# A change to a kernel

A Trainium2 kernel in raw Bass. Each change is traced through the code before it is run; then its result is given, and at the end why.

## The inputs

From the reference program:

~~~python
D_MODEL = 1024
BATCH = 1
SEQ = 512
DEPTH = 1
CHUNK = 64
EPS = 1e-6
ATT_HEADS = 16
ATT_KV_HEADS = 2
HEAD_DIM = 64
ATT_GROUP = ATT_HEADS // ATT_KV_HEADS
ATT_WIDTH = ATT_HEADS * HEAD_DIM
KV_WIDTH = ATT_KV_HEADS * HEAD_DIM
WINDOW = 128
WINDOW_CHUNKS = WINDOW // CHUNK
KEY_BLOCK = (WINDOW_CHUNKS + 1) * CHUNK
ROPE_DIM = HEAD_DIM // 4
ROPE_THETA = 500000.0
SG_BLOCK = 128
SG_GROUPS = 8
SG_WIDTH = 1024
SG_GROUP_WIDTH = SG_WIDTH // SG_GROUPS
N_BRANCHES = 2
IN_SIZES = [ATT_WIDTH, KV_WIDTH, KV_WIDTH, ATT_WIDTH,
            SG_WIDTH, SG_WIDTH, SG_WIDTH,
            N_BRANCHES * D_MODEL]
IN_WIDTH = int(sum(IN_SIZES))
IN_SPLITS = [int(s) for s in np.cumsum(IN_SIZES)[:-1]]
N_META = 16
D_MIX = D_MODEL
D_POOL = D_MIX // 4
POOL_WINDOWS = (2, 4, 8, 16)
POOL_GROUPS = len(POOL_WINDOWS)
POOL_GW = D_POOL // POOL_GROUPS
D_CONV = D_MIX // 4
CONV_K = 31
D_RNN = D_MIX - D_POOL - D_CONV
RG_HEADS = 8
RG_HD = D_RNN // RG_HEADS
RG_CONV_K = 4
RG_C = 8.0
def setup_inputs(seed=0):
    out = dict(first_inputs(seed))
    for name, value in second_inputs(seed + 1).items():
        if name != "x":
            out[name + "_2"] = value
    return out
def setup_inputs(seed=0):
    import zlib
    import numpy as np
    out = dict(_drawn_inputs(seed))
    spreads = {}
    factors = {'b_merge': 23.925,
     'att_sinks': 48.332,
     'sg_ln_g': 8.0,
     'sg_ln_b': 40.453,
     'convb_dw_b_2': 5.869,
     'convb_ln_g_2': 3.67,
     'convb_ln_b_2': 8.0,
     'rg_b_a_2': 62.499,
     'rg_b_x_2': 42.084,
     'sg_b': 3.02}
    for name, (base, spread) in spreads.items():
        noise = np.random.default_rng([zlib.crc32(name.encode()), seed]).standard_normal(out[name].shape)
        drawn = base * np.exp(spread * noise) if base else spread * noise
        out[name] = __import__('jax').numpy.asarray(drawn.astype(out[name].dtype))
    for name, factor in factors.items():
        out[name] = (out[name] * factor).astype(out[name].dtype)
    return out
~~~

## The kernel

This version passes the check below. Parts that the changes do not touch are left out, as marked.

~~~python
import concourse.bass as bass
from concourse import mybir
from contextlib import ExitStack
F32 = mybir.dt.float32
R32 = mybir.dt.float32r
ALU = mybir.AluOpType
ACT = mybir.ActivationFunctionType
AX = mybir.AxisListType
D = 1024
S = 512
NM = 16
SM = S + NM
# ... lines 13 to 21 left out
    def done(self, name, key=None, by=1):
        kind = self.kind(name)
        if kind not in self.sems:
            self.sems[kind] = self.new_sem("s_" + kind)
        self.count[kind] = self.count.get(kind, 0) + by
        self.value[name, key] = self.count[kind]
        return self.sems[kind], by
class Waits:
    def __init__(self, engine, book):
        self.engine, self.book, self.passed = engine, book, {}
    def wait_ge(self, name, key=None):
        kind = self.book.kind(name)
        value = self.book.value[name, key] if key is not None else self.book.count[kind]
        if self.passed.get(kind, 0) < value:
            self.passed[kind] = value
            self.engine.wait_ge(self.book.sems[kind], value)
# ... lines 38 to 44 left out
    def wait_ge(self, name, key=None):
        pass
# ... lines 47 to 82 left out
J_IN2, J_CG, J_OUT2, J_UP = 82, 92, 96, 104
# ... lines 84 to 90 left out
def build(nc, t):
    with ExitStack() as ctx:
# ... lines 93 to 95 left out
        Fm = sb("Fm", [128, 3, 4224])
# ... lines 97 to 102 left out
        ident = sb("ident", [128, 128])
# ... lines 104 to 109 left out
        with ExitStack() as first:
# ... lines 111 to 113 left out
            F3f = first.enter_context(nc.sbuf_tensor("F3", [128, 4096], F32))[:]
# ... lines 115 to 121 left out
        ps = ctx.enter_context(nc.psum_tensor("ps", [128, 8, 512], F32))
        def f(ap):
            return ap.bitcast(F32)
        F1f, F2f, F4f = (Fm[:, i, 0:4096] for i in range(3))
        F1, F2, F3, F4 = (F.rearrange("p (k n) -> p k n", k=8) for F in (F1f, F2f, F3f, F4f))
# ... lines 127 to 136 left out
        xn = F1f.rearrange("p (t c) -> p t c", t=4)
        rows = [F3f[:, 128 * i:128 * i + 128] for i in range(3)]
        rope = F4f[:, 0:1024].rearrange("p (c n) -> p c n", c=2)
# ... lines 140 to 200 left out
        pl = A14[:, 3208:4264].rearrange("p (c n) -> p c n", c=2)
        cg = A14[:, 4264:6312].rearrange("p (c n) -> p c n", c=4)
        sgt = A14[:, 6312:7368].rearrange("p (c n) -> p c n", c=2)
        cv = A14[:, 7368:8392].rearrange("p (c n) -> p c n", c=2)
        B4 = Fm[:, 2, :]
        xc = B4[:, 0:2112].rearrange("p (c n) -> p c n", c=4)
        w_set = [[B4[:, 2112 + 528 * i:2640 + 528 * i] for i in range(3)],
                 [B4[:, 3696:4224], P[:, 0:528], P[:, 528:1056]]]
        Hhf, Hlf = (h[:, 2:8].rearrange("p k n -> p (k n)") for h in (Hh, Hl))
        gin = [(Hhf[:, SM * c:SM * c + SM], Hlf[:, SM * c:SM * c + SM]) for c in range(4)]
        p_on, p_r = sm[:, 104:105], (sm[:, 105:106], sm[:, 106:107])
        side_sum = (tmp[:, 0, 0:512], tmp[:, 1, 0:512])
        pool_buf = (tmp[:, 5], tmp[:, 6])
        def at_cg(c):
            return ps[:, c, :] if c < 3 else cg[:, c]
        tmpf = tmp[:].rearrange("p i n -> p (i n)")
# ... lines 217 to 222 stand in the diff
        x_parts = [tuple(by4(a[:, c:c + 1024]) for c in (o, o + 1024))
                   for a, o in ((Hl_flat, 0), (Hl_flat, 2048), (x_part, 0))]
        x_sum = by4(tmpf[:, 2048:3072])
        x_sum7 = by4(x_sum_7[:])
        quarters = {(0, 0): F2f[:, 0:2048], (1, 0): F2f[:, 2048:4096], (0, 1): w12_w22[:, 0:2048],
                    (1, 1): tmpf[:, 0:2048]}
        w_sum3 = [by2(P[:, 1024:2048]), by2(w12_w22[:, 2048:3072])]
        acc = [by2(F4f[:, 1024 * i:1024 * i + 1024]) for i in range(4)]
        acc_of = {P11: 0, P_7: 1, P_5: 2, P_6: 3}
        kept = {P11: acc[3], P_7: acc[1], P12: by2(x_sum_7[:]), P_5: by2(P[:, 1024:2048])}
        less = {P11: acc[0], P_7: acc[2]}
        gl = P[:, 0:1024]
        R3, R4 = sm[:, 176:180], sm[:, 180:184]
        ssq, inverse = sm[:, 146:154], sm[:, 154:158]
        blocks, tiles = weight_blocks()
        n_tiles = len(tiles)
# ... lines 239 to 256 left out
        def turn_of(j):
            m = j - J_UP - 8
            return m - 2 if j >= down_tile(3, P_4, 0) else m
        def w_place(part, j):
# ... lines 261 to 263 left out
            elif m >= 0 and m % 5 < 2:
                w = w_more[:, m % 5, part]
            else:
                w = (whi, wlo)[part][:, (j if m < 0 else J_UP + 6 + m % 5) % 3].rearrange("p k n -> p (k n)")
# ... lines 268 to 280 left out
        def up_tile(part, n):
            return J_UP + 22 * part + n
        def down_tile(part, n, h):
            return J_UP + 22 * part + 8 + 2 * n + h
# ... lines 285 to 299 left out
        def y_half(rows, cols):
            return Y[:, rows, cols]
        def y_row(r, c0, n):
            return Y[:, r // 2, c0 // 512, r % 2, c0 % 512:c0 % 512 + n]
        def slot(u):
            return tmp[:, u % 7, 0:512]
        U_Q, U_ZA, U_PV, U_GATE, U_GS, U_SGO, U_META = 2, 10, 18, 34, 42, 50, 58
# ... lines 307 to 317 left out
        def sync_program(e, w):
            def load_block(blk):
                nm, r0, c0, kk, per = blocks[blk]
                src = t[nm][0][r0:r0 + 128 * kk, c0:c0 + 1024 // kk * per].rearrange("(k p) n -> p k n", p=128)
                if blk >= 2:
                    w.wait_ge("lo", last_tile(blk - 2))
                e.dma_start(raw_block(blk), src).then_inc(*b.done(f"raw_in{blk % 2}", blk, 16))
            def load_first(h):
                nm, r0, c0, _, _ = blocks[0]
                src = t[nm][0][r0 + 512 * h:r0 + 512 * h + 512, c0:c0 + 256].rearrange("(k p) n -> p k n", p=128)
                e.dma_start(raw_block(0)[:, 4 * h:4 * h + 4], src).then_inc(*b.done(f"first_in{h}", 0, 16))
# ... lines 329 to 343 left out
            for nm in ("final_g", "mix_norm_g_2", "mlp_norm_g_2", "final_norm_g_2", "b_merge", None, "pool_scale_2",
# ... lines 345 to 349 left out
                src = t[nm] if len(t[nm].shape) == 1 else t[nm][0]
                n = src.shape[0] // 128
                e.dma_start(rows[1][at_row:at_row + n], src.rearrange("(k p) -> k p", p=128)).then_inc(
# ... lines 353 to 374 left out
            for a, nm in enumerate(("rg_w_a_2", "rg_w_x_2")):
                for h in range(2):
                    src = t[nm][0].rearrange("(c h) i j -> h i c j", h=2)[h]
                    e.dma_start(wab[64 * h:64 * h + 64, a, :, 64 * h:64 * h + 64], src).then_inc(
                        *b.done("small_in", (a, h), 16))
            for h in range(2):
                src = t["pool_w_2"][0].rearrange("(c h) i j -> h i c j", h=2)[h]
                e.dma_start(wpl[64 * h:64 * h + 64, :, 64 * h:64 * h + 64], src).then_inc(
# ... lines 383 to 390 left out
            def load_quarter(part, q, r):
                src = t["w_down_2"][0][1024 * part + 512 * q:1024 * part + 512 * q + 512, 512 * r:512 * r + 512]
                e.dma_start(by4(quarters[q, r]), src.rearrange("(k p) n -> p k n", p=128)).then_inc(
                    *b.done(f"quarter{q}{r}_in", part, 16))
            def load_7(part):
                for h in range(2):
                    r0 = 1024 * part + 256 * h
                    src = t["w_down_2"][0][r0:r0 + 256, 512:1024]
                    e.dma_start(w_sum3[h], src.rearrange("(k p) n -> p k n", p=128)).then_inc(
                        *b.done("quarter7_in", (part, h), 16))
            for part in range(4):
# ... lines 402 to 415 left out
                    w.wait_ge(*low_ready(down_tile(part - 1, P_7, 0)))
                    w.wait_ge(*low_ready(down_tile(part - 1, P_7, 1)))
                    load_7(part)
                    w.wait_ge(*low_ready(down_tile(part - 1, P12, 0)))
                    w.wait_ge(*low_ready(down_tile(part - 1, P12, 1)))
                    w.wait_ge("w_sum_v", (part - 1, P_4, 1))
                    load_quarter(part, 1, 0)
                    w.wait_ge(*low_ready(down_tile(part - 1, P_3, 0)))
                    w.wait_ge(*low_ready(down_tile(part - 1, P_3, 1)))
                    load_quarter(part, 1, 1)
                    w.wait_ge(*low_ready(down_tile(part - 1, P_4, 1)))
                    load_quarter(part, 0, 1)
                load_block(up + 2)
                load_block(up + 3)
                if part == 0:
                    w.wait_ge("mlp_mean", 0)
# ... lines 432 to 437 stand in the diff
                e.dma_start(out_v[:, r, c0:c1], Z[:, r, c0:c1]).then_inc(*b.done("stored", (by, r), 16))
            w.wait_ge("stored", "all")
        def tensor_program(e, w):
            def product(j, groups, xh, xl, x_ready, ks=range(8), free=(), start=True, stop=True, tail=0, between={}):
                w.wait_ge("hi", j)
                kk = blocks[tiles[j][0]][3]
                ks = list(ks)
                order = []
                for part in (ks[:len(ks) - tail], ks[len(ks) - tail:]):
                    order += [(k, w_hi, x) for k in part for x in (xh, xl)] + [(k, w_lo, xh) for k in part]
                for g, banks in enumerate(groups):
                    for ev in free[g:g + 1]:
                        w.wait_ge(*ev)
                    for n, (k, of, x) in enumerate(order):
                        if (g, n) in between:
                            between[g, n]()
                        w.wait_ge(*x_ready(k))
                        if of is w_lo:
                            w.wait_ge("lo", j)
                        for bk, c0, c1 in banks:
                            mm = e.matmul(ps[:, bk, 0:c1 - c0], of(j)[:, k % kk, 128 * g:128 * g + 128], x[:, k, c0:c1],
                                          start=(start and n == 0), stop=(stop and n == len(order) - 1))
                    mm.then_inc(*b.done("products", (j, g)))
            def by_rows(js, xh, xl, x_ready, banks, free, after=None):
                for i, j in enumerate(js):
# ... lines 463 to 467 left out
                    for n, r in turns:
                        k, of, x = order[n]
                        w.wait_ge(*x_ready(k))
                        if of is w_lo:
# ... lines 472 to 474 left out
                        mm = e.matmul(ps[:, banks[r], :], x[:, k, 128 * r:128 * r + 128], of(j)[:, k % 2],
                                      start=(i == 0 and n == 0), stop=(i == 3 and n == 5))
                        if n == 5 and (i == 3 or r == 3):
                            mm.then_inc(*b.done("products", (j, r)))
                    if after is not None:
                        after(i)
            def turn(bk, k):
                for i in range(4):
                    mm = e.transpose(ps[:, bk, 128 * i:128 * i + 128], xn[:, i, 128 * k:128 * k + 128], ident[:])
# ... lines 484 to 504 left out
            e.transpose(ps[:, 3, 0:8], rows[0][0:8], ident[0:8, 0:8]).then_inc(*b.done("gn_turned", 0))
            x_turn(0)
            x_turn(1)
            def first_run(ks, of, xs):
                for i, k, x in [(i, k, x) for k in ks for x in xs for i in (1, 0)]:
                    if of is w_lo:
                        w.wait_ge("lo", ("first", i, k // 2))
                    elif k < 4:
# ... lines 513 to 516 left out
                    last = of is w_lo and k == 7
                    mm = e.matmul(ps[:, i, :], of(i)[:, k], x[:, k], start=(k == 0 and of is w_hi and x is Hh), stop=last)
                    if last:
                        mm.then_inc(*b.done("products", (i, 0)))
# ... lines 521 to 532 left out
            def h_product(j, bk, free, between={}):
                product(j, [[(bk, 0, 512)]], Hh, Hl, lambda k: ("x_low", k), free=free, between=between)
            for j in range(J_Q, J_ZA):
                h_product(j, j % 3, [("drained", j - 3)] if j >= 3 else [],
                          {(0, 6): lambda: spread(3, "row")} if j == 2 else {})
                if j == 3:
                    w.wait_ge("drained", 1)
                    for i in range(4):
                        mm = e.transpose(ps[:, 6, 128 * i:128 * i + 128], slot(1)[:, 128 * i:128 * i + 128], ident[:])
                    mm.then_inc(*b.done("v_turned", 0))
                if j == 6:
                    w.wait_ge("vec_in", ("cw", 1))
                    w.wait_ge("rotated", 2)
                    e.transpose(ps[:, 6, 0:104], rows[1][0:104], ident[0:104, 0:104])
                    e.transpose(ps[:, 6, 128:190], rows[2][0:62], ident[0:62, 0:62]).then_inc(*b.done("vec_turned", 0))
            w.wait_ge("meta_in", 0)
            w.wait_ge("rotated", 7)
            for k in range(8):
                e.transpose(ps[:, 7, 16 * k:16 * k + 16], mt[:, 128 * k:128 * k + 128], ident[0:16, 0:16])
# ... lines 552 to 574 left out
            def probs_turn(i):
# ... lines 576 to 584 left out
                for n, (h, k) in enumerate(pieces):
                    for part in range(2):
                        mm = e.transpose(ps4[:, 6 if n < whole else 7, part, h], Pf[:, u, part, h, 128 * k:128 * k + 128],
                                         ident[:])
# ... lines 589 to 624 left out
            def sg_weights():
                w.wait_ge("sg_in", 3)
                w.wait_ge("sg_v", (1, 2))
                for g in range(8):
                    mm = e.transpose(ps[:, 6 + g // 4, 128 * (g % 4):128 * (g % 4) + 128], wraw[:, 128 * g:128 * g + 128],
                                     ident[:])
                mm.then_inc(*b.done("sg_w_turned", 0))
            def sg_mix(i, h):
# ... lines 633 to 637 left out
                for g in range(4 * h, 4 * h + 4):
                    c = slice(128 * g, 128 * g + 128)
                    bk, o = 6 + g % 4 // 2, 256 * (g % 2)
                    e.matmul(ps[:, bk, o:o + 256], vnh[:, c], wt[:, g].rearrange("p s i -> p (s i)"), start=True,
                             stop=False)
                    mm = e.matmul(ps[:, bk, o:o + 128], vnl[:, c], wt[:, g, 0], start=False, stop=True)
# ... lines 644 to 661 left out
            def x_again(k):
                bk = 4 + k % 2
                w.wait_ge("x_again_in", 0)
                w.wait_ge(*(("x_again_set", k - 2) if k >= 2 else ("sg_v", (k, 0))))
                for i in range(4):
                    mm = e.transpose(ps[:, bk, 128 * i:128 * i + 128], xn2[:, i, 128 * k:128 * k + 128], ident[:])
# ... lines 668 to 719 left out
            def conv_mix():
# ... lines 721 to 723 left out
                for m in range(2):
                    n = 0
                    for c in range(2):
                        for of, x in ((ph, Hh), (ph, Hl), (pll, Hh)):
                            n += 1
                            mm = e.matmul(ps[:, 4 + m, :], of[:, c, 128 * m:128 * m + 128], x[:, 2 + c], start=(n == 1),
# ... lines 730 to 754 left out
            four = [[(bk, 0, 512)] for bk in range(4)]
            for h in range(2):
                j = J_OUT2 + 3 * h
                banks = four if h else [[(bk, 0, 512)] for bk in X1_BANKS]
                free = [("x1_kept", 0), ("x1_kept", 1), ("cg_low", 2), ("drained", 95)] if h else [
                    ("cg_low", 0), ("cg_low", 1), ("pool_out_low", 0), ("pool_out_low", 1)]
                product(j, banks, Hh, Hl, y2_ready, (0, 1), free=free, stop=False)
                for g in range(2):
                    between = {}
                    if h:
                        between = {(1, 2): conv_mix} if g else {
                            (0, 0): lambda: conv_sums(0), (0, 2): lambda: conv_sums(1), (1, 4): conv_spreads}
                    product(j + 1 + g, banks[2 * g:2 * g + 2], Hh, Hl, y2_ready, range(4, 8), start=False, stop=(h == 0),
                            tail=0 if h or g else 1, between=between)
            product(102, four, Hh, Hl, y2_ready, (2, 3), start=False)
            product(103, four, Hh, Hl, y2_ready, (2, 3), free=[("x1_late", 4 + m) for m in range(4)])
            def mlp_sums():
                w.wait_ge("mlp_ones", 0)
                w.wait_ge("mlp_sums_low", 0)
# ... lines 774 to 789 stand in the diff
                w.wait_ge("a_high", (part, n))
                turns = [(h, low, r) for h in range(2) for low in range(2) for r in range(2)]
                if (part, n) == (3, P_3):
                    turns.sort(key=lambda turn: turn[2])
                for h, low, r in turns:
                    j = down_tile(part, n, h)
                    w.wait_ge("hi", j)
                    ks = (2 * h, 2 * h + 1)
                    fresh = not (kept and part)
                    if h == 0 and low == 0 and fresh:
                        w.wait_ge(*down_free(part, n, r))
                    for k, x in ([(k, xh) for k in ks] if low else [(k, x) for x in (xh, xl) for k in ks]):
                        if x is xl:
                            w.wait_ge("a_low", (part, n))
                        if low:
                            w.wait_ge(*low_ready(j))
                        of = w_lo if low else w_hi
                        first = h == 0 and low == 0 and k == 0 and x is xh
                        last = h == 1 and low == 1 and k == 3
                        mm = e.matmul(ps[:, down_bank(part, n, r), :], x[:, k, 128 * r:128 * r + 128], of(j)[:, k % 2],
                                      start=(first and fresh), stop=(last and not (kept and part < 3)))
                    if low and (h or r):
# ... lines 812 to 818 stand in the diff
                    return "drained", up_tile(part, (4 if n == P11 else 6) + r)
                last = {P12: P11, P_5: P_7, P_6: P12}[n]
                return ("kept", (last, r)) if part == 3 else ("down_out", (part, last, r))
            for part in range(4):
                for n in range(8):
                    if part == 0:
                        free = (("conv_low", n) if n < 2 else ("x1_late", n) if n < 4 else ("x1_late", n - 4) if n < 6
                                else ("drained", up_tile(0, n - 4)))
                    else:
                        free = (("down_out", (part - 1, P_5 if n < 2 else P_6, n % 2)) if n < 4 else
                                ("drained", up_tile(part, n - 4)))
                    product(up_tile(part, n), [[(up_bank(part, n), 0, 512)]], A8h, A8l, lambda k: ("u3_low", k), MLP_ORDER,
# ... lines 831 to 839 stand in the diff
            w.wait_ge("a_low", (3, P_4))
            order = [(k, w_hi, x) for k in range(4) for x in (xh, xl)] + [(k, w_lo, xh) for k in range(4)]
            for r, c0, c1, bk in ((0, 0, 512, 6), (1, 0, 256, 7), (1, 256, 512, down_bank(3, P_5, 0))):
                if bk < 4:
                    w.wait_ge("kept", (P_5, 0))
                for m, (k, of, x) in enumerate(order):
                    j = down_tile(3, P_4, k // 2)
                    w.wait_ge("hi", j)
                    if of is w_lo:
                        w.wait_ge(*low_ready(j))
                    mm = e.matmul(ps[:, bk, 0:c1 - c0], x[:, k, 128 * r:128 * r + 128], of(j)[:, k % 2, c0:c1],
                                  start=(m == 0 and bk < 4), stop=(m == 11))
                mm.then_inc(*b.done("last_products", (2 + r, c0 // 256)))
        def scalar_program(e, w):
            def copy(out, src, scale=1.0):
                return e.activation(out, src, ACT.Copy, scale=scale)
            def cast(j):
                blk, i = tiles[j]
                if blk is not None:
                    w.wait_ge(f"raw_in{blk % 2}", blk)
                else:
                    part, n, h = i
                    if n in (P11, P12, P_3):
                        w.wait_ge(f"quarter{int(n != P11)}{int(n == P_3)}_in", part)
                    else:
                        by_dve = n == P_4 or (n, h) == (P_6, 1)
                        w.wait_ge(*(("w_sum_v", (part, n, h)) if by_dve else (w_sum_name(n, h), (part, n))))
                m = turn_of(j)
                before = j - 3 if m < 2 else j - 5 if m == j - J_UP - 8 else j - 7
# ... lines 869 to 875 stand in the diff
                copy(w_hi(j), raw_tile(j)).then_inc(*b.done("hi", j))
            def x_high(k):
                w.wait_ge("gn_set", 0)
                w.wait_ge("x_turned", k)
                copy(Hh[:, k], ps[:, 4 + k % 4, :], g_n[:, k:k + 1]).then_inc(*b.done("x_high", k))
            def first_high(i):
                w.wait_ge("first_in1", 0)
                copy(whi[:, i, 4:8], raw_block(0)[:, 4:8, 128 * i:128 * i + 128]).then_inc(*b.done("hi", i))
            def identity(key):
                copy(id_r, ident[:]).then_inc(*b.done("id_set", key))
            def table(fn):
                e.activation(sm[:, 107:108], ones[:, 0:1], fn)
            e.dma_start(ident[:], t["c_ident"]).then_inc(*b.done("ident_in", 0, 16))
            e.dma_start(rows[0][0:8], t["norm_g"][0].rearrange("(k p) -> k p", p=128)).then_inc(*b.done("gn_in", 0, 16))
            w.wait_ge("ones_set", 0)
            e.activation(sm[:, 25:26], ones[:, 0:1], ACT.Sqrt)
# ... lines 892 to 900 left out
            def q_high(k):
                j, e2 = k // 2, k % 2
                w.wait_ge("rotated", k + 1)
                for part in range(2):
                    o, y = 64 * part, q_at(part)[:, j, :, e2]
                    src = slot(U_Q + k)[o:o + 64].rearrange("p (n c) -> p n c", n=8)
                    copy(y[o:o + 64], src).then_inc(*b.done("q_high", (k, part)))
            def v_copies(n):
                o, dst, tg = v_pieces[n]
                w.wait_ge("v_low", 0)
                for i, d in enumerate((0, 64)):
                    copy(dst[d:d + 64], f(vv[o:o + 64])[:, *tg]).then_inc(*b.done("v_copied", 2 * n + i))
            def k_high(g):
                o, x = 64 * g, 64 - 64 * g
                w.wait_ge("rotated", 0)
                copy(kdh[o:o + 64, g], slot(0)[o:o + 64]).then_inc(*b.done("k_high", g))
                w.wait_ge("k_high", g)
                copy(kdh[x:x + 64, g], f(kdh[o:o + 64, g])).then_inc(*b.done("k_copied", (g, "high")))
                w.wait_ge("k_low", g)
                copy(kdl[x:x + 64, g], f(kdl[o:o + 64, g])).then_inc(*b.done("k_copied", g))
# ... lines 921 to 967 left out
            def probs_high(i):
# ... lines 969 to 971 left out
                if i < 4:
                    copy(pth4[:, 0, :, 1], ps4[:, 6, :, 1]).then_inc(*b.done("probs_high", (i, 0)))
                    copy(pth4[:, 1, :, 0], ps4[:, 7, :, 0]).then_inc(*b.done("probs_high", (i, 1)))
                else:
                    copy(pth[:, 0], ps[:, 6, :]).then_inc(*b.done("probs_high", (i, 0)))
                    copy(pth[:, 1], ps[:, 7, :]).then_inc(*b.done("probs_high", (i, 1)))
            def half_moved(i):
                w.wait_ge("values", i)
                w.wait_ge(*slot_free(U_PV + i))
                copy(slot(U_PV + i)[0:64], ps[64:128, 3, :]).then_inc(*b.done("half_moved", i))
# ... lines 982 to 993 left out
            def att_high(n):
                w.wait_ge("att_out", 15)
                copy(A8h[:, n], F2[:, n]).then_inc(*b.done("att_high", n))
            def sg_values(h):
                w.wait_ge("row_factor", 0)
                for r, bk in enumerate(((4, 1, 2, 0), (5, 6, 7, 3))[h]):
                    w.wait_ge("products", (J_V + 4 * h + 3, r))
                    e.activation(vt[:, r, 512 * h:512 * h + 512], ps[:, bk, :], ACT.Gelu,
# ... lines 1002 to 1025 left out
            def vn_high(i):
# ... lines 1027 to 1029 left out
                copy(vnh, vn).then_inc(*b.done("vn_high", i))
# ... lines 1031 to 1052 left out
            for n in range(8):
                cast(60 + n)
                if n == 2:
                    w.wait_ge("small_in", "all")
                    w.wait_ge("sg_products", (3, 1))
                    copy(sh, smallw).then_inc(*b.done("small_high", 0))
                w.wait_ge("drained", J_GS + n)
                w.wait_ge("vn_scaled", 3)
                e.activation(F3[:, n], slot(U_GS + n), ACT.Sigmoid, bias=bm[:, 8 + n:9 + n]).then_inc(
                    *b.done("gs_gate", n))
                w.wait_ge("gated", 3)
                w.wait_ge("products", (J_GS - 1, 0))
                copy(A8h[:, n], F4[:, n]).then_inc(*b.done("sg_high", n))
            def x_again(k):
                w.wait_ge("x_again_turned", k)
                w.wait_ge("sg_low", k)
                copy(F4[:, k], ps[:, 4 + k % 2, :]).then_inc(*b.done("x_again_set", k))
# ... lines 1070 to 1072 left out
            for n in range(8):
# ... lines 1074 to 1077 left out
                w.wait_ge("products", (J_SGO - 1, 0))
                copy(Hh[:, n], F1[:, n]).then_inc(*b.done("y_high", n))
            w.wait_ge("meta_scaled", 0)
            w.wait_ge("products", (J_WO - 1, 0))
            tm = slot(U_META)[:, 0:128].rearrange("p (k n) -> p k n", k=8)
            copy(AMh[:, :, 0:16], tm).then_inc(*b.done("meta_high", 0))
            for n in range(8):
# ... lines 1085 to 1089 left out
                e.activation(sq[n % 2] if n else sq[2], F3[:, n], ACT.Square).then_inc(*b.done("square", n))
            def side(c, k):
# ... lines 1092 to 1097 left out
                copy(dst, ub[:, c, k:k + 512], cw[:, c, k:k + 1]).then_inc(*b.done("side", (c, k)))
# ... lines 1099 to 1110 left out
            def xc_high(c):
                w.wait_ge("xc_set", c)
                copy(gin[c][0], xc[:, c]).then_inc(*b.done("xc_high", c))
# ... lines 1114 to 1140 left out
            def pool_high(c):
                w.wait_ge("pool_mixed", c)
                copy(Hh[:, c], pl[:, c, 16:SM]).then_inc(*b.done("pool_high", c))
            def pool_out(c):
                w.wait_ge("pool_products", c)
                copy(Hh[:, c], ps[:, 4 + c, :], psc[:, c:c + 1]).then_inc(*b.done("pool_out_high", c))
# ... lines 1147 to 1149 left out
            def cg_high(c):
                w.wait_ge("cg_times", c)
                copy(Hh[:, 4 + c], at_cg(c)).then_inc(*b.done("cg_high", c))
            def x1_keep(m):
                w.wait_ge("products", (J_OUT2 + 1 + m // 2, m % 2))
                w.wait_ge("rec_root", m)
                copy(cxp[:, m, 0:512], ps[:, X1_BANKS[m], :]).then_inc(*b.done("x1_kept", m))
# ... lines 1157 to 1164 left out
            copy(R1s, ps[:, 7, :]).then_inc(*b.done("r1_set", 0))
# ... lines 1166 to 1251 left out
            for c in range(2):
                w.wait_ge("conv_silu", c)
                copy(Hh[:, 2 + c], cv[:, c]).then_inc(*b.done("conv_in_high", c))
            cast(103)
            w.wait_ge("conv_products", 1)
            for m in range(2):
                copy(Hh[:, 2 + m], ps[:, 4 + m, :]).then_inc(*b.done("conv_high", m))
            def u3_high(m):
                w.wait_ge("x1_late", m)
                w.wait_ge("products", (J_OUT2 - 1, 0))
                copy(A8h[:, m], F3[:, m], g_u[:, m:m + 1]).then_inc(*b.done("u3_high", m))
            cast(104)
            for m in range(4, 8):
                u3_high(m)
            cast(105)
            for m in range(4):
                u3_high(m)
            def mlp_square(n):
                m = MLP_ORDER[n]
                w.wait_ge("x1_late", m)
                w.wait_ge("scanned", 3)
# ... lines 1273 to 1283 stand in the diff
                else:
                    w.wait_ge("x_sum", (part, n))
                if (part, n) > (0, 2):
                    before = 7 * part + n - 3
                    w.wait_ge("products", (down_tile(before // 7, before % 7, 1), 1))
                else:
                    w.wait_ge("products", (J_UP - 1, 3))
                copy(x_slot(part, n)[0], x_operand(n)).then_inc(*b.done("a_high", (part, n)))
            cast(106)
            w.wait_ge("products", (J_UP - 1, 3))
            copy(ones_r, ones[:]).then_inc(*b.done("mlp_ones", 0))
            for n in range(4):
                mlp_square(n)
            cast(107)
            for n in range(4, 8):
                mlp_square(n)
            w.wait_ge("mlp_sum", 7)
            copy(sums_h, sq[2]).then_inc(*b.done("mlp_sums_high", 0))
            cast(108)
            w.wait_ge("mlp_inverse", 0)
            e.activation(RB, RB, ACT.Sqrt).then_inc(*b.done("mlp_factor", 0))
            def act_square(part, n):
                w.wait_ge("drained", up_tile(part, n))
                e.activation(X[:, n], X[:, n], ACT.Square).then_inc(*b.done("act_set", (part, n)))
            def keep(n):
                for r in range(2):
                    bank = ps[:, down_bank(3, n, r), :]
                    w.wait_ge("products", (down_tile(3, n, 1), r))
                    w.wait_ge("vector_step", "spread")
                    if n in less:
                        copy(less[n][:, r], bank, -1.0).then_inc(*b.done("less", (n, r)))
                    copy(kept[n][:, r], bank).then_inc(*b.done("kept", (n, r)))
# ... lines 1316 to 1324 stand in the diff
                    a_high(0, n - 5)
            cast(down_tile(0, P11, 0))
            act_square(0, 5)
            cast(down_tile(0, P11, 1))
            act_square(0, 6)
            for h in range(2):
                cast(down_tile(0, P_7, h))
            for part in range(4):
                if part:
                    for n in range(8):
                        cast(up_tile(part, n) + 4)
                        if n:
                            act_square(part, n - 1)
                        if n in (4, 5):
                            a_high(part, n - 4)
                        if (part, n) == (3, 6):
# ... lines 1341 to 1368 left out
            def scale(r, c0):
                w.wait_ge("final_factor", 0 if r < 2 else r)
                w.wait_ge("times_g" if r < 2 else "times_g_by_pool", r)
                copy(Z[:, r, c0:1024], Z[:, r, c0:1024], R4[:, r:r + 1]).then_inc(*b.done("scaled_scalar", r))
# ... lines 1373 to 1394 left out
        def vector_program(e, w):
            def step():
                return b.done("vector_step")
            def low(out, src, high):
                return e.tensor_tensor(out, src, f(high), ALU.subtract)
            def scaled(out, bk, R, j):
                e.tensor_tensor(out, ps[:, bk, :], R, ALU.mult).then_inc(*b.done("drained", j))
# ... lines 1402 to 1447 left out
            def rotate(n, j, bk, u):
# ... lines 1449 to 1451 left out
                w.wait_ge("products", (j, 0))
                e.stream_shuffle(ps[:, pb, :], ps[:, bk, :], SWAPPED).then_inc(*b.done("swapped", n))
# ... lines 1454 to 1456 left out
                scaled(out, bk, rope[:, 0, :], j)
# ... lines 1458 to 1463 left out
            def q_low(k):
                j, e2 = k // 2, k % 2
                for part in range(2):
                    o, x, y = 64 * part, 64 - 64 * part, q_at(part)[:, j, :, e2]
                    src = slot(U_Q + k)[o:o + 64].rearrange("p (n c) -> p n c", n=8)
                    w.wait_ge("q_high", (k, part))
                    low(y[x:x + 64], src, y[o:o + 64]).then_inc(*b.done("q_low", k if part else (k, 0)))
# ... lines 1471 to 1475 left out
            w.wait_ge("products", (1, 0))
# ... lines 1477 to 1507 left out
            e.tensor_scalar(md, ident[0:16, 0:16], mss, None, ALU.mult).then_inc(*b.done("meta_diag", 0))
# ... lines 1509 to 1514 left out
            for k in range(8):
                j = J_ZA + k
                w.wait_ge("products", (j, 0))
# ... lines 1518 to 1523 left out
            for o in range(2):
                src = by_head[64 * o:64 * o + 64, :, o].broadcast_to([64, 4, 2, 2])
                e.tensor_copy(sinks4[64 * o:64 * o + 64], src).then_inc(*b.done("sinks_set", o))
# ... lines 1527 to 1541 left out
            def values(i):
# ... lines 1543 to 1548 left out
                for part in (1, 0):
                    o = 64 * part
                    src = ps[o:o + 64, 3, 256 * part:256 * part + 256].rearrange("p (t e n) -> p t e n", t=2, e=2)
# ... lines 1552 to 1554 left out
                    e.tensor_tensor(dst, src, dst, ALU.mult).then_inc(*b.done("att_out", (i, 0) if part else i))
# ... lines 1556 to 1584 left out
            for j in range(J_U, J_V):
                k = j - J_U
                w.wait_ge("products", (j, 0))
# ... lines 1588 to 1608 left out
            def gate_scaled(n):
                j = J_GATE + 4 * (n // 2) + n % 2 if n < 8 else J_GS + n - 8
                w.wait_ge("products", (j, 0))
                w.wait_ge(*slot_free(U_GATE + n))
                scaled(slot(U_GATE + n), ROTATING[(j - J_GATE) % 4], RB, j)
            def att_gated(n):
                j = J_GATE + 4 * (n // 2) + 2 + n % 2
                w.wait_ge("products", (j, 0))
# ... lines 1617 to 1717 left out
            for n in range(8):
                j = J_SGO + n
                w.wait_ge("products", (j, 0))
                w.wait_ge("gs_gate", n)
                w.wait_ge(*slot_free(U_SGO + n))
                scaled(slot(U_SGO + n), ROTATING[n % 4], F3[:, n], j)
# ... lines 1724 to 1736 left out
            for n in range(8):
                j = J_WO + n
                w.wait_ge("products", (j, 0))
                w.wait_ge("x_again_set", n)
                e.tensor_tensor(F3[:, n], ps[:, ROTATING[n % 4], :], F4[:, n], ALU.add).then_inc(*b.done("drained", j))
                w.wait_ge("drained", j)
                e.tensor_scalar(AMh[:, n, 16:SM], F3[:, n], fm[:, n:n + 1], None, ALU.mult).then_inc(*step())
                w.wait_ge("vector_step")
                e.scalar_tensor_tensor(AMl[:, n, 16:SM], F3[:, n], fm[:, n:n + 1], f(AMh[:, n, 16:SM]), ALU.mult,
# ... lines 1746 to 1781 left out
            def pair_scaled(out, j):
                b0, b1 = pair_banks(j)
                w.wait_ge("products", (j, 0))
# ... lines 1785 to 1789 left out
            def conv_input(c):
                b0, b1 = pair_banks(VALUE2[c])
                w.wait_ge("products", (VALUE2[c], 0))
# ... lines 1793 to 1795 left out
            def rescale(n):
                w.wait_ge("r1_set", 0)
                e.scalar_tensor_tensor(F3[:, n], F3[:, n], g_f[:, n:n + 1], ps[:, 7, :], ALU.mult, ALU.mult).then_inc(
                    *b.done("rescaled", n))
            def rescale_late(n):
                w.wait_ge("r1_set", 0)
                e.scalar_tensor_tensor(F3[:, n], F3[:, n], g_f[:, n:n + 1], R1s, ALU.mult, ALU.mult).then_inc(
# ... lines 1803 to 1831 left out
            def pool_mix(c):
                bufs = pool_buf
                src, lo = pl[:, c], 1
# ... lines 1835 to 1837 left out
                for n, d in enumerate(steps):
# ... lines 1839 to 1841 left out
                    if d == steps[-1]:
                        e.scalar_tensor_tensor(dst[:, 16:SM], src[:, 16 - d:SM - d], p_on, src[:, 16:SM], ALU.mult,
                                               ALU.add).then_inc(*step())
                    else:
                        e.tensor_tensor(dst[:, lo:SM], src[:, lo:SM], src[:, lo - d:SM - d], ALU.add).then_inc(*step())
                    src, lo = dst, lo + 2 * d
                w.wait_ge("vector_step")
                e.scalar_tensor_tensor(pl[:, c, 16:SM], src[:, 16:SM], p_r[c], pl[:, c, 16:SM], ALU.mult,
# ... lines 1850 to 1857 left out
            def cg_scaled(c):
                j = J_CG + c
                w.wait_ge("products", (j, 0))
# ... lines 1861 to 1938 left out
            def x1_add(m):
                w.wait_ge("x1_kept", m)
                e.tensor_tensor(F3[:, m], F3[:, m], cxp[:, m, 0:512], ALU.add).then_inc(*b.done("x1_added", m))
# ... lines 1942 to 1983 left out
            def x1_late(m):
                w.wait_ge("products", (102 + (m < 4), m % 4))
                w.wait_ge(*(("rescaled", m) if m >= 4 else ("x1_added", m)))
                e.tensor_tensor(F3[:, m], ps[:, m % 4, :], F3[:, m], ALU.add).then_inc(*b.done("x1_late", m))
            def u3_low(m):
                w.wait_ge("u3_high", m)
                e.scalar_tensor_tensor(A8l[:, m], F3[:, m], g_u[:, m:m + 1], f(A8h[:, m]), ALU.mult,
                                       ALU.subtract).then_inc(*b.done("u3_low", m))
            for m in (4, 0):
                x1_late(m)
                x1_late(m + 1)
                u3_low(m)
                x1_late(m + 2)
                u3_low(m + 1)
                x1_late(m + 3)
# ... lines 1999 to 2001 left out
                w.wait_ge("mlp_square", n)
                if n > 1:
                    w.wait_ge("mlp_sum", n - 1)
                e.tensor_tensor(sq[2], sq[2], sq[n % 2], ALU.add).then_inc(*b.done("mlp_sum", n))
            w.wait_ge("mlp_sums_high", 0)
            low(sums_l, sq[2], sums_h).then_inc(*b.done("mlp_sums_low", 0))
            w.wait_ge("mlp_row_sums", 0)
            e.tensor_scalar(RB, ps[:, 6, :], 1.0 / D, EPS, ALU.mult, ALU.add).then_inc(*b.done("mlp_mean", 0))
            w.wait_ge("mlp_mean", 0)
            e.reciprocal(RB, RB).then_inc(*b.done("mlp_inverse", 0))
            def act(part, n):
                j = up_tile(part, n)
                if n == 0:
                    w.wait_ge(*(("a_low", (part - 1, P_4)) if part else ("products", (J_UP - 1, 3))))
                w.wait_ge("products", (j, 0))
# ... lines 2017 to 2022 stand in the diff
                w.wait_ge("act_set", (part, 3 if n == P_7 else 7))
                if old is not None:
                    w.wait_ge("a_low", (part, old))
                elif part:
                    w.wait_ge("a_low", (part - 1, P_3))
                e.tensor_tensor(x_operand(n), one, other, ALU.subtract).then_inc(*b.done("x_sum", (part, n)))
            def a_low(part, n):
                w.wait_ge("a_high", (part, n))
                low(x_slot(part, n)[1], x_operand(n), x_slot(part, n)[0]).then_inc(*b.done("a_low", (part, n)))
            def w_sum(part, n, h):
                q, r, old = (1, 1, P_5) if n == P_6 else (1, 0, P_6)
                w.wait_ge(f"quarter{q}{r}_in", part)
                w.wait_ge(*low_ready(down_tile(part, old, h)))
                e.tensor_tensor(quarter(0, 1, h), quarter(0, 1, h), quarter(q, r, h), ALU.add).then_inc(
                    *b.done("w_sum_v", (part, n, h)))
            def w_low(part, i):
                j = down_tile(part, 0, 0) + i
                w.wait_ge("hi", j)
                low(w_lo(j), raw_tile(j), w_hi(j)).then_inc(*b.done("w_low", j))
            def add(y, x, op=ALU.add):
                e.tensor_tensor(y, y, x, op).then_inc(*step())
                w.wait_ge("vector_step")
            def out(part, n):
                for r in range(2):
                    bank = ps[:, down_bank(part, n, r), :]
                    y = y_half(0, 0)[:, r] if n == P12 else acc[acc_of[n]][:, r]
                    w.wait_ge("products", (down_tile(part, n, 1), r))
                    signal = b.done("down_out", (part, n, r))
# ... lines 2051 to 2057 stand in the diff
                w.wait_ge("shared_in", P_5)
                for r in range(2):
                    w.wait_ge("products", (down_tile(3, P_6, 1), r))
                    e.tensor_tensor(acc[3][:, r], ps[:, down_bank(3, P_6, r), :], less[P11][:, r], ALU.add).then_inc(
                        *b.done("down_out", (3, P_6, r)))
            spread_sums = ((acc[3], acc[0], ALU.subtract), (y_half(0, 0), acc[0], ALU.add), (acc[2], acc[3], ALU.add),
                           (y_half(0, 1), acc[2], ALU.add), (y_half(1, 1), acc[2], ALU.add),
                           (y_half(1, 1), acc[1], ALU.add), (y_half(1, 0), acc[1], ALU.subtract),
                           (y_half(1, 0), acc[3], ALU.subtract))
            for part in range(4):
                for n in range(8):
                    act(part, n)
                    if part == 3 and n < 6:
                        w.wait_ge("down_out", (2, P_6, 1))
                        for k in {0: (0, 1), 1: (2, 3)}.get(n, (n + 2,)):
                            add(*spread_sums[k])
# ... lines 2074 to 2079 stand in the diff
                    if n == 5:
                        a_low(part, P_7)
                    if n == 6:
                        for i in (0, 1, 2, 3) if part < 3 else (0, 1, 2, 3, 10, 11):
                            w_low(part, i)
                x_sums(part, P_5)
                w_low(part, 4)
                a_low(part, P12)
                w_low(part, 5)
                if part < 3:
                    out(part, P11)
                w_low(part, 6)
                a_low(part, P_5)
                x_sums(part, P_6)
                if part < 3:
                    out(part, P_7)
# ... lines 2096 to 2124 left out
            def last_add(r, i, bk, c0, n):
                y = y_row(r, c0, n)
                w.wait_ge(*(("products", (down_tile(3, P_3, 1), r)) if r < 2 else ("last_products", (r, i))))
                e.tensor_tensor(y, ps[:, bk, 0:n], y, ALU.add).then_inc(*b.done("last_added", (r, i)))
# ... lines 2129 to 2156 left out
            w.wait_ge("down_out", (3, P_6, 1))
# ... lines 2158 to 2181 left out
        def gpsimd_program(e, w):
# ... lines 2183 to 2225 left out
            def w_sum(part, n, h):
# ... lines 2227 to 2229 left out
                elif n == P_5:
# ... lines 2231 to 2234 left out
                src = t["w_down_2"][0][r0:r0 + 256, c0:c0 + 512].rearrange("(k p) n -> p k n", p=128)
                e.dma_start(w_sum3[h] if n == P_7 else quarter(0, 1, h), src, accum_op=ALU.add).then_inc(
# ... lines 2237 to 2290 left out
            def add_to(name, y, src, n, after=None):
# ... lines 2292 to 2295 left out
                e.dma_start(y, src, accum_op=ALU.add).then_inc(*b.done(name, n, 16))
# ... lines 2297 to 2305 left out
            w.wait_ge("down_out", (3, P_6, 1))
# ... lines 2307 to 2372 left out
~~~

## The check

Each version is built for the chip and then run in the instruction-level simulator with its race detector on. The run must end, and the outputs must be finite and agree with the reference within bounds. A version can fail by a data race, a semaphore race, a deadlock, NaN or inf, wrong values, a read of memory that it has not written, or a refusal by the build. The simulator fills memory that was never written with NaN and refuses most reads of bytes that still belong to an earlier tile.

## Change 1, to the kernel above

~~~diff
--- before.py
+++ after.py
@@ -217,6 +217,8 @@
         ones_r, sums_h, sums_l = Ah[:, 4096:4224], x_part[:, 0:512], x_part[:, 512:1024]
         Z = X[:].rearrange("p k n -> p (k n)").rearrange("p (t c) -> p t c", t=4)
         Y = F1f.rearrange("p (r c t n) -> p r c t n", r=2, c=2, t=2)
+        Y_pieces = F1f.rearrange("p (x c f) -> p x c f", c=4, f=32)
+        turned = F4f.rearrange("p (i x f) -> p i x f", i=4, f=32)
         Hl_flat = Hl[:].rearrange("p k n -> p (k n)")
         by4 = lambda ap: ap.rearrange("p (k n) -> p k n", k=4)
         by2 = lambda ap: ap.rearrange("p (k n) -> p k n", k=2)
@@ -432,6 +434,11 @@
                     load_7(0)
                     row = t["final_norm_g_2"].rearrange("(a n) -> a n", a=1).broadcast_to([128, 1024])
                     e.dma_start(gl, row).then_inc(*b.done("final_g_in", 0, 16))
+                    w.wait_ge("residual_blocks", 7)
+                    for c in range(4):
+                        for i in range(4):
+                            e.dma_start(Y_pieces[32 * i:32 * i + 32, :, c], turned[32 * c:32 * c + 32, i]).then_inc(
+                                *b.done("residual_in", (c, i), 16))
             for by, r, c0, c1 in (("vector", 0, 0, 512), ("scalar", 0, 512, 1024), ("scalar", 1, 512, 1024), ("vector", 1, 0, 512),
                                   ("scalar", 2, 512, 1024), ("vector", 2, 0, 512), ("vector", 3, 0, 512)):
                 w.wait_ge("scaled_" + by, r)
@@ -774,16 +781,6 @@
                 for n, x in enumerate((sums_h, sums_l)):
                     mm = e.matmul(ps[:, 6, :], ones_r, x, start=(n == 0), stop=(n == 1))
                 mm.then_inc(*b.done("mlp_row_sums", 0))
-            def residual(n):
-                bk = 7 - n % 2
-                if n > 1:
-                    w.wait_ge("residual_set", n - 2)
-                elif n == 1:
-                    w.wait_ge("mlp_mean", 0)
-                w.wait_ge("x1_late", n)
-                for i in range(4):
-                    mm = e.transpose(ps[:, bk, 128 * i:128 * i + 128], F3[:, n, 128 * i:128 * i + 128], ident[:])
-                mm.then_inc(*b.done("residual_turned", n))
             def down(part, n):
                 xh, xl = x_slot(part, n)
                 kept = n in (P_3, P_4)
@@ -812,7 +809,7 @@
                         mm.then_inc(*b.done("products", (j, r)))
             def down_free(part, n, r):
                 if n == P_4:
-                    return "residual_set", 7 - r
+                    return "mlp_mean", 0
                 if n == P_3:
                     return "drained", up_tile(0, r)
                 if n in (P11, P_7):
@@ -831,9 +828,6 @@
                             free=[free], tail=0 if part or n else 2)
                     if part == 0 and n == 2:
                         mlp_sums()
-                    if part == 0 and 3 <= n < 7:
-                        residual(2 * n - 6)
-                        residual(2 * n - 5)
                 for n in range(7 if part < 3 else 6):
                     down(part, n)
             xh, xl = x_slot(3, P_4)
@@ -869,7 +863,7 @@
                 if in_w_last(j):
                     w.wait_ge("lo", J_UP + 22 * 3 + 7)
                 elif m in (0, 1):
-                    w.wait_ge("residual_turned", 7)
+                    w.wait_ge("residual_blocks", 7)
                 elif before >= 0:
                     group = 1 if tiles[before][0] is None else {8: 0, 4: 1, 2: 3}[tile_rows(before)]
                     w.wait_ge("products", (before, group))
@@ -1273,11 +1267,6 @@
                 if n >= 3:
                     w.wait_ge("mlp_sum", n - 2)
                 e.activation(sq[n % 2] if n else sq[2], F3[:, m], ACT.Square).then_inc(*b.done("mlp_square", n))
-            def residual(n):
-                w.wait_ge("x1_late", 3)
-                w.wait_ge("residual_turned", n)
-                src = ps[:, 7 - n % 2, :].rearrange("p (r t c) -> p r t c", r=2, t=2)
-                copy(Y[:, :, n // 4, :, 128 * (n % 4):128 * (n % 4) + 128], src).then_inc(*b.done("residual_set", n))
             def a_high(part, n):
                 if n in (P11, P12, P_4):
                     w.wait_ge("act_set", (part, 3 if n == P11 else 7))
@@ -1316,9 +1305,6 @@
             for n in range(3, 8):
                 if n < 6:
                     cast(up_tile(0, n) + 2)
-                if n < 7:
-                    residual(2 * n - 6)
-                    residual(2 * n - 5)
                 for i in {3: (0,), 4: (1, 2), 5: (3,), 6: (4,)}.get(n, ()):
                     act_square(0, i)
                 if n in (5, 6):
@@ -2017,6 +2003,13 @@
                 w.wait_ge("mlp_factor", 0)
                 e.scalar_tensor_tensor(X[:, n], ps[:, up_bank(part, n), :], 0.0, RB, ALU.max, ALU.mult).then_inc(
                     *b.done("drained", j))
+            def residual(n):
+                to = F4f.rearrange("p (i r c t m f) -> p r c t i m f", i=4, r=2, c=2, t=2, m=4)
+                of = F3[:, n].rearrange("p (r t i f) -> p r t i f", r=2, t=2, i=4)
+                w.wait_ge("products", (J_UP - 1, 3))
+                for r in range(2):
+                    signal = b.done("residual_blocks", n) if r else step()
+                    e.transpose(to[:, r, n // 4, :, :, n % 4], of[:, r]).then_inc(*signal)
             def x_sums(part, n):
                 one, other, old = {P_7: (x_half(1, 0), x_half(0, 0), None), P_5: (x_half(1, 0), x_half(1, 1), None),
                                    P_6: (x_half(0, 0), x_sum, P_5), P_3: (x_half(0, 1), x_sum, P_6)}[n]
@@ -2051,7 +2044,7 @@
                     if n != P12 and part == 0:
                         e.tensor_copy(y, bank).then_inc(*signal)
                     else:
-                        w.wait_ge(*(("down_out", (part - 1, n, r)) if part else ("residual_set", 7)))
+                        w.wait_ge(*(("down_out", (part - 1, n, r)) if part else ("residual_in", (3, 3))))
                         e.tensor_tensor(y, bank, y, ALU.add).then_inc(*signal)
             def last_sum():
                 w.wait_ge("y11_in", P11)
@@ -2074,6 +2067,9 @@
                         if n == 5:
                             b.value["vector_step", "spread"] = b.count["vector_step"]
                     if n == 3:
+                        if part == 0:
+                            for m in range(8):
+                                residual(m)
                         x_sums(part, P_7)
                     if n == 4:
                         a_low(part, P11)
~~~

### Trace

1. Hunks in order.
 - Setup: adds `Y_pieces`, a view of F1f, and `turned`, a view of F4f (`Fm[:, 2, 0:4096]`).
 - Sync program, part 0: adds a wait on `residual_blocks` 7, then 16 DMAs from `turned` into `Y_pieces`, each adding 16 to `residual_in`.
 - Tensor program: removes `residual(n)`, its PE transposes in banks 6 and 7 and its `residual_turned`; `down_free` for P_4 becomes `"mlp_mean", 0`; the calls after up products 3 to 6 go.
 - Scalar program: `cast` with m 0 or 1 waits for `residual_blocks` 7; the PSUM-to-Y copies (`residual_set`) and their calls go.
 - Vector program: adds `residual(n)`, two 32x32-block transposes from F3 into F4f; `out` for P12 in part 0 waits for `residual_in` (3, 3); eight residuals run at n == 3 of part 0.

2. Is the new layout the old one? The old path gave Y[p, r, n//4, t, 128*(n%4)+c] = F3[c, n, 128*(2r+t)+p]. The new input index is 256r + 128t + 32i + f. The Trainium skill says a Vector transpose handles independent 32x32 blocks, so partition 32q+j, slot (i, r, c, t, m), element f' holds F3[32q+f', n, 256r+128t+32i+j]. The DMA with (c=q, i) moves those rows to partitions 32i..32i+31 and to piece q of x = (r, c, t, m).
 The flat Y column inside (r, c, t) becomes 128m + 32q + f', which is feature 128n + 32q + f' of the token on partition 32i+j. For n=0, r=0 and for n=7, r=1 this agrees with the old map. Sizes: 4*2*2*2*4*32 = 4096 and 32*4*32 = 4096. The mapping is right.

3. Are the operands legal? The output view `to[:, r, n//4, :, :, n%4]` is [128, 2, 4, 32] with steps 128, 1024 and 1; the input is [128, 2, 4, 32], contiguous. Both are in SBUF on all 128 partitions, with at most three free dims. The DMA sides are [32, 32, 32] with partitions in dim 0 only; runs are 32 elements. F3 is declared F32; the declaration behind `sb("Fm", ...)` is left out. Nothing printed is refused.

4. Is F3 ready when Vector reads it? `residual` waits for `products` (J_UP-1, 3), and `act(0, 0)` to `act(0, 3)` have by then waited for up products. Those products wait on `u3_low` for every k, and each `u3_low` follows `u3_high`, which waits `x1_late`. All eight F3 columns are therefore complete. The later overwrite of F3's space, if w_more lies there, is covered by `w.wait_ge("residual_blocks", 7)` in `cast`: the second half of each residual signals in Vector order.

5. Do the removed waits leave PSUM open? Bank 6 was last read by `e.tensor_scalar(RB, ps[:, 6, :], ...)`, which signals `mlp_mean`; that is the new P_4 wait. Bank 7's earlier readers, `rescale` and `R1s` among them, came before it on the same chain. The transposes that used 6 and 7 in between are gone, so P_4 needs nothing more. `residual_set` has no remaining printed waiter, and `residual_turned` has none either.

6. Can the new waits deadlock? Sync waits for `residual_blocks` 7, which Vector reaches at part 0, n == 3, needing up products 0 to 3 and `act` only. `load_7(0)` and blocks up+2, up+3 are issued before that wait. The wait sits before part 1's loads, and the lines of part 0's loads are partly left out. Nothing printed shows a cycle. `residual_in` (3, 3) is the 16th increment: 256 in total, the full count, so no partial count meets it. Its `kind` mapping is left out.

7. How long must F4f hold `turned`? The 16 DMAs read it, and `residual_in` says when they are done. Who writes F4f next? `acc = [by2(F4f[:, 1024 * i:1024 * i + 1024]) for i in range(4)]` with `acc_of = {P11: 0, P_7: 1, P_5: 2, P_6: 3}`. So acc[i] is exactly `turned[:, i]`: acc[0] is columns 0 to 1023, the source of the DMAs (c, 0) for c = 0..3.

8. Which wait precedes the first write of acc[0]? After the n loop the Vector program runs `x_sums(part, P_5)`, `w_low(part, 4)`, `a_low(part, P12)`, `w_low(part, 5)`, then `if part < 3: out(part, P11)`. In `out(0, P11)`, r = 0: y = acc[0][:, 0], then `w.wait_ge("products", (down_tile(part, n, 1), r))`, then `if n != P12 and part == 0: e.tensor_copy(y, bank)`. No `residual_in` wait is on this branch. It stands only in the else branch, which P12 takes in part 0, and the printed sequence reaches `out(0, P11)` and `out(0, P_7)` first (no `out(part, P12)` is printed before them). Nor has Vector waited for it earlier: the body of the part 0 loop is fully printed, and no such wait is there.

9. Could the order come through another engine? `products` of down_tile(0, P11, 1) needs `a_high` and `a_low` of (0, P11), the casts and the low halves of its weights, and `down_free`, which for P11 returns `"drained", up_tile(...)`. The casts of P11 wait on `quarter00_in` for part 0 and on `residual_blocks` 7. `residual_blocks` means the Vector transposes ended, that is, that the DMA source is written, not that it has been read.
 P_7 depends on the `w_sum3` fill that starts at `load_7(0)`, issued before the residual DMAs. Everything sync issues after them belongs to part 1 or later, which part 0's P11 cannot need. No chain reaches the completion of a residual DMA.

10. Does sync's queue help? The skill says DMAs finish when the full semaphore increment has arrived, and that placing DMAs on the same queue or engine is not a substitute for waiting on it. Vector's tensor_copy into acc[0] and the DMA reads of `turned[..., 0]` are thus unordered. The same holds for `out(0, P_7)` writing acc[1] against the DMAs (c, 1). Later acc[2] and acc[3] writes come in `out` for P_5 and P_6, after P12 in the down order if `out` follows it; those lines are left out.

11. Does the Y side add another race? The P12 add into Y waits for `residual_in` (3, 3), so the DMA writes land before it. Y's previous occupants in F1 belong to stages finished before J_UP. That side closes.

12. Weighing: layout, PSUM reuse and the F3 chain hold. The certain fault is the write after read on F4f: Vector copies `bank` into acc[0] and acc[1] with only `products` waited for, while 8 DMAs may still be reading those bytes. Real timing may often be kind, but the detector looks for order, and none exists on any schedule. Had the values been spoiled, the residual would come out wrong, yet the race is met first. The forecast is a reported data race on F4f between the residual DMAs and `out(0, P11)`.

Verdict before the run: it fails with a data race (chance of passing: 5 in 100).

### Result

The version failed with a data race.

~~~text
RaceCondition: Single-core race (core 0)
WRITE(Fm) without proper synchronization with prior op READ(Fm) that updates s_residual_in to 16, but this WRITE only waited on s_residual_in >= 0. The prior op is SDMA packets on HWDGE queue of SP (qSPDynamicHW) engines 0,1,2,3,4,5,6,7,8,9,10,11,12,13,14,15 (#109 on engine 0).
Prior Instruction I-233 :  SP DMACopy wait:S[s_residual_blocks]>=8 out=[dt.float32@Fm_set:[[12672, 32], [128, 32], [1, 32]]] in=[dt.float32@Fm_set+8448:[[12672, 32], [32, 32], [1, 32]]] queue=qSPDynamicHW mode=Copy oob_is_err=True cce_op=AluOpType.bypass single_packet=False ant_dge_precooked=False  update:S[s_residual_in]+=16
Current Instruction I-3166 : DVE TensorCopy wait:S[s_products]>=136 out=[dt.float32@Fm_set+8448:[[12672, 128], [1, 512]]] in=[dt.float32@ps_set:[[4096, 128], [1, 512]]]  update:S[s_down_out]++1
~~~

## Trying a fix

Step 8 found this. I-233 is the first residual DMA, reading `Fm` from element 8448, which is `turned` and `acc[0]`. I-3166 is the `tensor_copy` of `out(0, P11)` there, waiting on `s_products` 136 but on `s_residual_in` 0. The copy branch must wait for `residual_in` (3, 3).

~~~diff
--- before.py
+++ after.py
@@ -2043,4 +2043,5 @@
                     signal = b.done("down_out", (part, n, r))
                     if n != P12 and part == 0:
+                        w.wait_ge("residual_in", (3, 3))
                         e.tensor_copy(y, bank).then_inc(*signal)
                     else:
~~~

The full count of 256 means all 16 DMAs have read `turned`, so every first write of `acc` through this branch is ordered. Sync reaches the DMAs after `residual_blocks` 7 and its earlier loads, none of which appears to need `out(0, P11)`, so a deadlock is unlikely. The later P12 wait is then already passed in Vector order. The remaining risk is a hidden second race, at the left-out placements or in banks 6 and 7, or wrong residual values. Chance of passing: 84 in 100.

The patched version passed the check.

The run confirms that the wait before the copy closes the reported race in the simulator, with no deadlock behind it and outputs within bounds; the patched version was not run on a chip. It orders the first writes of all four `acc` slots after the residual DMAs. It gives up the overlap of the first `acc` copies with the residual DMAs; the transposes and DMAs of the change stay. The try's doubt about banks 6 and 7 rested partly on left-out lines. The printed code shows no other place to mend.

## Why change 1 failed

The rule is the Trainium skill's DMA page: only the full completion increment shows that a DMA is done. A wait on the event that filled the source proves nothing about its reading. The starting kernel had the same unguarded copy, but there the residual went through PSUM to Y and no residual DMA read F4f. A chip lacks that order too, so Y could receive down sums; whether the DMAs would lag that far is not run.

The trace in hindsight. The forecast was right. Steps 7 and 8 decided it.

Step 8 is false in "the body of the part 0 loop is fully printed": lines 2096 to 2124, after `out(part, P_7)`, are left out. Everything in that body up to the first `out` is printed, so the finding stands.

Step 5 rested on left-out lines for bank 7's earlier users, and step 11 for F1's. Step 12's "Real timing may often be kind" is a guess. Step 6's doubt about the mapping is settled: the message names the semaphore `s_residual_in`, and `kind(name)` takes no key, so the 16 DMAs share it. The pass of the patched version leaves the layout, operands and P_4 wait of steps 2, 3 and 5 unrefuted in the simulator.

To carry over. When a change makes a DMA read a buffer that is later reused, perhaps under another view, follow every branch that writes the reused bytes, and check that each write is ordered after the DMA's full completion count, by its own wait or by one before it, and not only after the event that filled its source.
